# A change to a kernel

A Trainium2 kernel in raw Bass. Each change is traced through the code before it is run; then its result is given, and at the end why.

## The inputs

From the reference program:

~~~python
D_MODEL = 1024
BATCH = 1
SEQ = 512
DEPTH = 1
EPS = 1e-6
POOL_WINDOWS = (2, 4, 8, 16)
POOL_GROUPS = 4
POOL_WIDTH = D_MODEL // 2
POOL_GROUP_DIM = POOL_WIDTH // POOL_GROUPS
DN_HEADS = 8
DN_HEAD_DIM = 128
DN_WIDTH = DN_HEADS * DN_HEAD_DIM
CONV_WIDTH = 4
CHUNK = 64
PEER_HEADS = 8
N_KEYS = 128
N_EXPERTS = N_KEYS * N_KEYS
PEER_TOPK = 16
PEER_HALF = 128
PEER_QUERY_DIM = 2 * PEER_HALF
PEER_BLOCK = 64
SPLIT_POINTS = (
    POOL_WIDTH,
    POOL_WIDTH + 3 * DN_WIDTH,
    POOL_WIDTH + 4 * DN_WIDTH,
    POOL_WIDTH + 4 * DN_WIDTH + DN_HEADS,
    POOL_WIDTH + 4 * DN_WIDTH + 2 * DN_HEADS,
    POOL_WIDTH + 4 * DN_WIDTH + 2 * DN_HEADS + D_MODEL,
)
IN_COLS = POOL_WIDTH + 4 * DN_WIDTH + 2 * DN_HEADS + 2 * D_MODEL
HEAD_DIM = 64
NSA_HEADS = 8
NSA_KV_HEADS = 2
SWA_HEADS = 8
SWA_KV_HEADS = 2
CMP_BLOCK = 32
CMP_STRIDE = 16
CMP_HIDDEN = 256
SLC_BLOCK = 64
N_SELECT = 16
NSA_WINDOW = 512
SWA_WINDOW = 128
Q_BLOCK = 128
RMS_EPS = 1e-6
NEG = -1e30
def setup_inputs(seed=0):
    out = dict(first_inputs(seed))
    for name, value in second_inputs(seed + 1).items():
        if name != "x":
            out[name + "_2"] = value
    return out
def setup_inputs(seed=0):
    import zlib
    import numpy as np
    out = dict(_drawn_inputs(seed))
    spreads = {}
    factors = {'b_ada_2': 4.03, 'g_post_2': 2.67, 'pe_cmp_k_2': 64.0, 'pe_cmp_v_2': 8.0}
    for name, (base, spread) in spreads.items():
        noise = np.random.default_rng([zlib.crc32(name.encode()), seed]).standard_normal(out[name].shape)
        drawn = base * np.exp(spread * noise) if base else spread * noise
        out[name] = __import__('jax').numpy.asarray(drawn.astype(out[name].dtype))
    for name, factor in factors.items():
        out[name] = (out[name] * factor).astype(out[name].dtype)
    return out
~~~

## The kernel

This version passes the check below. Parts that the changes do not touch are left out, as marked.

~~~python
import numpy as np
import concourse.bass as bass
from concourse import mybir
from contextlib import ExitStack
D = 1024
S = 512
P = 128
KT = D // P
TT = S // P
HEADS = 8
HD = 128
TOPK = 16
RING = 8
EPS = 1e-6
EXPERTS_A = 128
GROUP = 4
# ... lines 17 to 44 left out
STREAM = {}
# ... lines 46 to 52 left out
class Steps:
    def __init__(self, sem, first, names):
        self.sem, self.at = sem, {}
        for name in first:
            self.at[0, name] = len(self.at) + 1
        for rnd in range(HEADS // 2):
            for name in names:
                if name[0] != "+":
                    self.at[rnd, name] = len(self.at) + 1
                elif rnd < HEADS // 2 - 1:
# ... lines 63 to 65 left out
def program(nc, x_in, stream, params_in, consts_in, keys_in, out):
# ... lines 67 to 75 left out
    with ExitStack() as ctx:
        def sb(name, cols, dt=f32):
            return ctx.enter_context(nc.sbuf_tensor(name, [P, cols], dt))
        def sem(name):
            return ctx.enter_context(nc.semaphore(name))
# ... lines 81 to 86 left out
        RS = sb("rstd", S)
        small = sb("small", 1024)
        work_at = -(-nc.sbuf_base // 32) * 32
        work = sb("work", 31600)
        ps = ctx.enter_context(nc.psum_tensor("ps", [P, 8, 512], f32))
# ... lines 92 to 112 left out
        XT = view(acts, 0, KT, S)
        XN = view(acts, KT * S, KT, S)
# ... lines 115 to 117 left out
            def take(self, *dims):
                v = view(self.base, self.at, *dims)
                self.at += int(np.prod(dims))
                return v
        sm = Region(small)
        w_mix, w_ffn, w_final, w_mid, w_sum, w_post = (sm.take(KT) for x in range(6))
# ... lines 124 to 152 left out
        QP = r2.take(4, S)
# ... lines 154 to 159 left out
        PICK = [nc.alloc_sbuf_tensor_at(f"pick_{z}", [P, TOPK * 512], mybir.dt.bfloat16, offset=work_at + 4 * (PICK_AT + 4096 * z))[:, :]
# ... lines 161 to 165 left out
        IDENT_H = nc.alloc_sbuf_tensor_at("ident_half", [P, P], mybir.dt.bfloat16, offset=work_at + 4 * r2.at)[:, :]
# ... lines 167 to 171 left out
        def split_at(name, base, at, *dims):
            t = nc.alloc_sbuf_tensor_at(name, [P, int(np.prod(dims))], mybir.dt.float32r, offset=base + 4 * at)
            return view(t, 0, *dims)
        XH, XL = split_at("x_hi", work_at, 0, KT, S), split_at("x_lo", work_at, 4096, KT, S)
        DH, RING_LO = split_at("down_hi", work_at, 28672, 2, 1024), split_at("ring_lo", ring_at, 0, RING, 1024)
        r3 = Region(work, 8192)
        ONE_A, ONE_B = r3.take(16, P), r3.take(16, P)
# ... lines 179 to 184 stand in the diff
        GG = view(work, 26624, 2, CD, GROUP, BLOCK_T)
        ROW = view(work, 20480, ROWS, 1024)
        YTOK = (view(work, 25600, 1024), view(work, 6144, 1024))
        Y_BACK = view(work, 4096, TU, 1024)
# ... lines 189 to 196 left out
        X_LO = split_at("xn_lo", acts_at, KT * S, KT, S)
        W_NEXT1 = split_at("w_hi_1_next", work_at, 20 * S, 1024)
        X_HI1, W_HI1 = split_at("xn_hi_1", acts_at, 0, KT, S), split_at("w_hi_1", work_at, IN_HI, 2, 1024)
        XA_HI = nc.alloc_sbuf_tensor_at("pool_hi", [P, 4 * (16 + S)], mybir.dt.float32r, offset=work_at + 4 * SIDE)[:, :]\
            .rearrange("p (g n) -> p g n", g=4)[:, :, 16:]
        XA_LO = split_at("pool_lo", work_at, SIDE + 4 * (16 + S), 4, S)
        BA_ROWS = RS[0:16, :]
        BA_HI, BA_LO = split_at("ba_hi", work_at, IN_HI + 2048, KT * 16), split_at("ba_lo", work_at, IN_HI + 2176, KT * 16)
# ... lines 205 to 208 left out
        SQ1 = view(work, 0, KT, S)
        W_NEXT2 = split_at("w_hi_2_next", work_at, r5.at + KT * S + 2048, 1024)
        Q_TURNED = view(work, r5.at + KT * S + 2048, 2, S)
        X_HI2, W_HI2 = split_at("xn_hi_2", work_at, r5.at, KT, S), split_at("w_hi_2", work_at, r5.at + KT * S, 2, 1024)
# ... lines 213 to 218 left out
        Z_HI, Z_LO = split_at("delta_hi", work_at, 0, KT, S), split_at("delta_lo", work_at, 24 * S, KT, S)
        M_HI1, W_HID = split_at("merged_hi_1", work_at, 8 * S, KT, S), split_at("w_hi_d", work_at, 16 * S, 2, 1024)
        W_NEXTD = split_at("w_hi_d_next", work_at, 20 * S, 1024)
# ... lines 222 to 227 left out
        O_HI, O_LO = split_at("attn_hi", work_at, 8 * S, 8, S), split_at("attn_lo", work_at, 0, 8, S)
        M_HI2 = split_at("merged_hi_2", work_at, 32 * S, KT, S)
        w_loaded = [sem(f"w_loaded_{s}") for s in range(RING)]
        tile_done = sem("tile_done")
        bank_free = [sem(f"bank_free_{b}") for b in range(4)]
# ... lines 233 to 235 left out
        rs_out, norm_diag, norm_bc = sem("rs_out"), sem("norm_diag"), sem("norm_bc")
        norm_sq, norm_acc, norm_sum, norm_part = sem("norm_sq"), sem("norm_acc"), sem("norm_sum"), sem("norm_part")
# ... lines 238 to 270 left out
        gate_written = sem("gate_written")
        look_hi, look_lo, look_gelu = sem("look_hi"), sem("look_lo"), sem("look_gelu")
        look_stored = [sem(f"look_stored_{p}") for p in range(2)]
        gate_loaded = [sem(f"gate_loaded_{p}") for p in range(2)]
        gelu_done, w_done, y_done, acc_done = sem("gelu_done"), sem("w_done"), sem("y_done"), sem("acc_done")
# ... lines 276 to 281 stand in the diff
        gates_loaded, gates_ready = [sem(f"gates_loaded_{t}") for t in range(8)], sem("gates_ready")
        index_ready, row_used, w_look = sem("index_ready"), sem("row_used"), sem("w_look")
        row_loaded = [sem(f"row_loaded_{b}") for b in range(ROWS)]
        value_loaded = [sem(f"value_loaded_{b}") for b in range(4)]
        w_hi = sem("w_hi")
        xn_hi, xn_lo = sem("xn_hi"), sem("xn_lo")
        tile_hi, tile_lo, ba_hi, ba_lo = sem("tile_hi"), sem("tile_lo"), sem("ba_hi"), sem("ba_lo")
# ... lines 289 to 337 left out
            return base[0] if later is None else later * base[1] + base[0]
        def pair_side(v, level, side):
            return v.rearrange("p (a s n) -> p a s n", s=2, n=2 ** level)[:, :, side, :]
        IN_TILES, DN_TILES, Q_TILES, IN2_TILES, OUT_TILES = 56, 16, 16, 41, 16
        SPLIT_BEFORE = {STREAM["w_in"]: 0, STREAM["dn_up"]: IN_TILES, STREAM["query"]: IN_TILES + DN_TILES,
# ... lines 343 to 349 stand in the diff
        X_IN, X_DELTA, X_MERGED, X_IN2, X_ATTN, X_MERGED2 = range(6)
        block = ctx.enter_context(nc.Block())
        @block.sync
        def _(sp):
            for q in range(4):
# ... lines 355 to 451 left out
            for k in range(KT):
# ... lines 453 to 456 left out
                sp.dma_start(out[:, k * S:(k + 1) * S], XT[:, k, :]).then_inc(out_written, 16)
            sp.wait_ge(out_written, 16 * KT)
        @block.gpsimd
        def _(pool):
# ... lines 461 to 469 left out
            for g in range(4):
                pool.wait_ge(bank_free[g], 1)
# ... lines 472 to 477 left out
                link(g_.tensor_tensor(RS16, RS16, XA[:, g, 16:32], ALU.subtract))
                link(g_.tensor_scalar(src[:, 16:], src[:, 16:], 1.0 / 2 ** (g + 1), None, ALU.mult))
                link(g_.tensor_tensor(XA[:, g, 16:], src[:, 16:], XA[:, g, 16:], ALU.subtract))
                link(g_.tensor_copy(XA[:, g, 16:32], RS16))
            g_.memset(RS16, 0.0).then_inc(pool_ready, 1)
            def add_squares(sq, ready, before, done):
                for k in range(1, KT - 1):
                    pool.wait_ge(ready, before + k + 1)
# ... lines 486 to 523 left out
            for d in range(KT):
                pool.wait_ge(bank_free[d % 4], (60 + d) // 4 + 1)
                g_.tensor_tensor(XN[:, d, :], GT[:, d, :], GT[:, 8 + d, :], ALU.add).then_inc(merged, 1)
# ... lines 527 to 580 left out
            for m in range(108, 113):
                pool.wait_ge(bank_free[m % 4], m // 4 + 1)
# ... lines 583 to 606 left out
            for d in range(KT):
                pool.wait_ge(bank_free[(121 + d) % 4], (121 + d) // 4 + 1)
                g_.tensor_tensor(XN[:, d, :], GT2[:, d, :], GT2[:, 8 + d, :], ALU.add).then_inc(merged, 1)
# ... lines 610 to 612 left out
            g_.tensor_tensor(XT[:, 1, :], XT[:, 1, :], ZZ[:, 1, :], ALU.add).then_inc(pool_out, 1)
            pool.wait_ge(dup_done, 64)
        @block.scalar
        def _(act):
# ... lines 617 to 621 left out
            def take(m, dst, func):
                return nc.scalar.activation(dst, ps[:, m % 4, :], func)
            def hid_high(t):
# ... lines 625 to 628 left out
                nc.scalar.activation(hid_tile(t), ring[:, n % RING, :], ACT.Copy).then_inc(tile_hi, 1)
# ... lines 630 to 636 left out
            def x_high(k, src, dst):
                nc.scalar.activation(dst[:, k, :], src[:, k, :], ACT.Copy).then_inc(xn_hi, 1)
# ... lines 639 to 653 left out
            for k in range(KT):
                act.wait_ge(norm_part, k + 1)
# ... lines 656 to 658 left out
            nc.scalar.activation(BA_HI, param("w_ba"), ACT.Copy).then_inc(ba_hi, 1)
# ... lines 660 to 662 left out
            for m in range(4):
# ... lines 664 to 666 left out
                take(m, XA[:, m, 16:], ACT.Copy).then_inc(bank_free[m % 4], 1)
            def raw_of(y, i=None):
# ... lines 669 to 672 left out
                take(4 + y, RAW[:, y % 2, 3:], ACT.Copy).then_inc(bank_free[y % 4], 1)
# ... lines 674 to 687 left out
            for u in range(8):
                act.wait_ge(tile_done, 29 + u)
                tile_high(0, 30 + u, W_HI1)
                take(28 + u, Z[:, u, :], ACT.Silu).then_inc(bank_free[u % 4], 1)
            act.wait_ge(pool_ready, 1)
            for u in range(16):
                act.wait_ge(tile_done, 37 + u)
                tile_high(0, 38 + u, W_HI1)
                take(36 + u, GT[:, u, :], ACT.Sigmoid).then_inc(bank_free[u % 4], 1)
            for g in range(4):
                act.wait_ge(pooly_done, g + 1)
                nc.scalar.activation(XA_HI[:, g, :], ps[:, 4 + g, :], ACT.Copy,
                                     scale=param("pool_scale")[:, g:g + 1]).then_inc(yt_ready, 1)
            act.wait_ge(ba_done, 1)
            nc.scalar.activation(BA_ROWS, ps[0:16, 4, :], ACT.Copy).then_inc(ba_a, 1)
# ... lines 703 to 707 left out
            link(nc.scalar.activation(sp_a, sp_a, ACT.Exp, scale=-1.0))
# ... lines 709 to 721 left out
            for r in range(HEADS // 2):
# ... lines 723 to 747 left out
                def ktok(p, h, s, b):
                    act.wait_ge(dT[p].sem, dT[p].done(r, "turn"))
                    nc.scalar.activation(four(s.kt), ps[:, b, :], ACT.Copy).then_inc(dA[p].sem, 1)
                def e(p, h, s, b):
                    act.wait_ge(dV[p].sem, dV[p].done(r, "diff"))
                    nc.scalar.activation(s.ed, s.ed, ACT.Exp, scale=-1.0)
# ... lines 754 to 757 left out
                def lts(p, h, s, b):
                    act.wait_ge(dT[p].sem, dT[p].done(r, "lt"))
                    nc.scalar.activation(four(s.df), ps[:, b + 2, :], ACT.Copy).then_inc(dA[p].sem, 1)
# ... lines 761 to 765 left out
                for l in range(1, LEVELS):
                    def x(p, h, s, b):
                        act.wait_ge(dT[p].sem, dT[p].done(r, f"x{l}"))
                        nc.scalar.activation(four(s.x), ps[:, b, :], ACT.Copy).then_inc(dA[p].sem, 1)
# ... lines 770 to 777 left out
                for c in range(TT):
                    def vn(p, h, s, b):
                        act.wait_ge(dT[p].sem, dT[p].done(r, f"v{c}"))
                        nc.scalar.activation(s.vn, ps[:, b + 1, 0:P], ACT.Copy).then_inc(dA[p].sem, 1)
# ... lines 782 to 792 left out
                def oroot(p, h, s, b):
# ... lines 794 to 796 left out
                    nc.scalar.activation(s.ors, s.oss, ACT.Sqrt, scale=1.0 / HD, bias=const("eps")[:, 0:1])\
# ... lines 798 to 804 left out
            for p0 in ADA_PART:
                last = nc.scalar.activation(ADA_ROWS[p0:p0 + 1, :].rearrange("p (b n) -> p b n", b=2),
                                            ps[p0:p0 + 1, 3:8:4, :], ACT.Copy)
            last.then_inc(ada_rows, 1)
            nq = STREAM["query"]
# ... lines 810 to 817 stand in the diff
                for later in NEXT_HIGH.get(t, ()):
                    hid_high(later)
                if t < KT:
                    act.wait_ge(merged, t + 1)
                    x_high(t, XN, M_HI1)
                else:
# ... lines 824 to 836 stand in the diff
                nc.scalar.activation(DH[:, a % 2, :], ring[:, a % RING, :], ACT.Copy).then_inc(down_hi, 1)
            for hz in range(17):
                if hz < 16:
# ... lines 840 to 847 stand in the diff
                if hz:
                    q = hz - 1
                    act.wait_ge(sc_done, q + 1)
                    if q >= 2:
                        act.wait_ge(topk_done, q - 1)
                    nc.scalar.activation(SC[:, q % 2, :, :].rearrange("p c t -> p (c t)"), ps[:, 4 + q % 4, :],
                                         ACT.Copy).then_inc(sc_ready, 1)
            nc.scalar.activation(zero_exp[:, 0:1], ea[:, 0:1], ACT.Copy).then_inc(gate_out, 4)
# ... lines 856 to 861 left out
            def look_high(t):
# ... lines 863 to 866 left out
                nc.scalar.activation(SH[:, g % 2, t % GROUP, :], ring[:, n % RING, :], ACT.Copy).then_inc(look_hi, 1)
# ... lines 868 to 875 left out
            def high_up(b, i=None):
# ... lines 877 to 879 left out
                nc.scalar.activation(UH[:, b % 4, :], ring[:, b % RING, :], ACT.Copy).then_inc(up_hi, 1)
            def high_act(b, i=None):
                act.wait_ge(prod_done, nth((b + 1, 8), i))
                nc.scalar.activation(WH[:, b % 4, :], HD_IN[:, b // GROUP % 2, b % GROUP, :], ACT.Copy).then_inc(w_hi, 1)
            for a in range(AHEAD):
# ... lines 885 to 891 left out
                for n, dst in enumerate((I1T, I2T, GTT)):
                    if a == (26, 26, 27)[n]:
                        act.wait_ge(turned, n + 1)
                        nc.scalar.activation(dst, ps[:, 4 + n, 0:LD], ACT.Copy).then_inc(turned_read, 1)
# ... lines 896 to 899 left out
            for t in range(GROUP, LOOKED):
# ... lines 901 to 904 left out
                elif g >= 0 and t % GROUP == 1:
# ... lines 906 to 911 left out
            def gate_rows(x):
                act.wait_ge(onehot_a, x + 1)
                for u in range(4 * (x % 4), 4 * (x % 4) + 4):
                    last = nc.scalar.activation(ONE_A[:, u, :], ONE_A[:, u, :], ACT.Copy, scale=GTT[:, 4 * x + u % 4:4 * x + u % 4 + 1])
                last.then_inc(gated_a, 1)
            def gate_copy(x):
# ... lines 918 to 920 left out
                nc.scalar.activation(GB[:, :, x % 16 * 4:x % 16 * 4 + 4], ps[:, 4 + x % 4, :].rearrange("p (t i) -> p i t", t=4), ACT.Copy)\
# ... lines 922 to 962 left out
            for n, (c, h) in enumerate(UP_PARTS):
                act.wait_ge(turned, 3 + n + 1)
                nc.scalar.activation(Y_BACK[:, c, h * 512:(h + 1) * 512], ps[:, up_bank(c, h), :], ACT.Copy)\
                    .then_inc(turned_read, 1)
            for d in range(KT):
                act.wait_ge(acc_done, 8 + d + 1)
                nc.scalar.activation(XN[:, d, :], XT[:, d, :], ACT.Square, scale=w_sum[:, d:d + 1]).then_inc(norm_sq, 1)
                if d < 3:
                    square(d, XT, SQ1, final_sq)
            for d in range(3, KT):
                square(d, XT, SQ1, final_sq)
            root(SUM_MID, SUM_BANK, eps_mid)
            for k in range(KT):
                act.wait_ge(norm_part, 2 * KT + k + 1)
                nc.scalar.activation(X_HI2[:, k, :], XN[:, k, :], ACT.Identity, bias=mod[:, k:k + 1]).then_inc(xn_hi, 1)
            def fill_high(t):
# ... lines 979 to 981 left out
                nc.scalar.activation(W_HI2[:, t % 2, :], ring[:, n % RING, :], ACT.Copy).then_inc(tile_hi, 1)
            for u in range(21):
# ... lines 984 to 991 left out
                take(92 + u, dst, ACT.Silu if 8 <= u < 16 else ACT.Copy).then_inc(bank_free[u % 4], 1)
            for t in range(23, 27):
                fill_high(t)
            def fill_take(f):
# ... lines 996 to 998 left out
                nc.scalar.activation(FG[:, f % 2, :], ps[:, 3, :], ACT.Copy).then_inc(fill_free, 1)
# ... lines 1000 to 1045 left out
            def out_high(t):
# ... lines 1047 to 1050 left out
                nc.scalar.activation(out_tile(t), ring[:, n % RING, :], ACT.Copy).then_inc(tile_hi, 1)
# ... lines 1052 to 1070 left out
            for t in range(OUT_TILES):
# ... lines 1072 to 1082 left out
                if t >= 8:
                    d, m = t - 8, 129 + t - 8
                    nc.scalar.activation(SQ1[:, d, :], ps[:, m % 4, :], ACT.Square).then_inc(norm_sq, 1)
                    nc.scalar.activation(ZZ[:, d, :], ps[:, m % 4, :], ACT.Copy, scale=w_post[:, d:d + 1])\
                        .then_inc(bank_free[m % 4], 1)
# ... lines 1088 to 1091 left out
        def _(dve):
# ... lines 1093 to 1103 left out
            def scaled(k, src, dst, weight, bank=SUM_BANK):
                return v.scalar_tensor_tensor(dst[:, k, :], src[:, k, :], weight[:, k:k + 1], ps[:, bank, :],
                                              ALU.mult, ALU.mult)
            def hid_low(t):
                n = nd + t
                dve.wait_ge(tile_hi, SPLIT_BEFORE[nd] + t + 1)
                v.tensor_tensor(RING_LO[:, n % RING, :], ring[:, n % RING, :], hid_tile(t).bitcast(f32),
                                ALU.subtract).then_inc(tile_lo, 1)
            def tile_low(n0, t, hi, i=None, own=None):
                n = n0 + t
                dve.wait_ge(tile_hi, nth((SPLIT_BEFORE[n0] + t + 1, 8), i))
                h = hi[:, t % 2, :] if own is None else own
                v.tensor_tensor(RING_LO[:, n % RING, :], ring[:, n % RING, :], h.bitcast(f32),
                                ALU.subtract).then_inc(tile_lo, 1)
            def x_low(j, k, src, hi, lo):
                dve.wait_ge(xn_hi, 8 * j + k + 1)
                v.tensor_tensor(lo[:, k, :], src[:, k, :], hi[:, k, :].bitcast(f32), ALU.subtract).then_inc(xn_lo, 1)
# ... lines 1121 to 1127 left out
            for k in range(1, KT):
                dve.wait_ge(norm_sq, SQ_MIX + k + 1)
# ... lines 1130 to 1132 left out
            last.then_inc(norm_acc, 1)
# ... lines 1134 to 1137 left out
            dve.wait_ge(norm_bc, SUM_MIX)
            for k in range(KT + 1):
                if k < KT:
                    scaled(k, XT, XN, w_mix).then_inc(norm_part, 1)
# ... lines 1142 to 1147 left out
            v.tensor_tensor(BA_LO, param("w_ba"), BA_HI.bitcast(f32), ALU.subtract).then_inc(ba_lo, 1)
# ... lines 1149 to 1154 left out
            with dve.Fori(0, 3) as i:
                for u in range(8):
                    tile_low(0, 6 + u, W_HI1, i)
                    raw, y = RAW[:, u % 2, :], CONV[:, u % 2, :]
                    dve.wait_ge(bank_free[u % 4], i * 2 + (u // 4 + 2))
# ... lines 1160 to 1170 left out
            for g in range(4):
                dve.wait_ge(yt_ready, g + 1)
                v.scalar_tensor_tensor(XA_LO[:, g, :], ps[:, 4 + g, :], param("pool_scale")[:, g:g + 1],
                                       XA_HI[:, g, :].bitcast(f32), ALU.mult, ALU.subtract).then_inc(ba_lo, 1)
            def gated_pool(u):
                dve.wait_ge(tile_done, 53 + u)
                for d in (2 * u, 2 * u + 1):
                    v.tensor_tensor(GT[:, d, :], GT[:, d, :], ps[:, d % 4, :], ALU.mult).then_inc(bank_free[d % 4], 1)
# ... lines 1179 to 1202 left out
            for r in range(HEADS // 2):
# ... lines 1204 to 1238 left out
                def diff(p, h, s, b):
                    dve.wait_ge(dT[p].sem, dT[p].done(r, "decay"))
                    link(v.tensor_tensor(s.df, bank(b), over(gc[:, :, h], 2, P), ALU.subtract))
# ... lines 1242 to 1250 left out
                def level0(p, h, s, b):
                    dve.wait_ge(dA[p].sem, dA[p].done(r, "lts"))
                    link(v.tensor_tensor(s.tt, s.df, over(const("block")[:, 0:P], 1, TT), ALU.mult))
                    v.tensor_tensor(s.tt, over(ident, 1, TT), s.tt, ALU.subtract).then_inc(dV[p].sem, 1)
# ... lines 1255 to 1262 left out
                for l in range(1, LEVELS):
                    def up(p, h, s, b):
                        dve.wait_ge(dT[p].sem, dT[p].done(r, f"tx{l}"))
                        dve.wait_ge(dV[p].sem, dV[p].done(r, "t" if l == 1 else f"u{l - 1}"))
                        def less(x, side, pb):
                            o = pair_side(x, l, side)
                            return v.tensor_tensor(o, o, ps[:, b + 2, pb:pb + 256].rearrange("p (a n) -> p a n", n=2 ** l),
                                                   ALU.subtract)
# ... lines 1271 to 1314 left out
            for d in range(KT):
                dve.wait_ge(tile_done, nd + d + 1)
                v.tensor_tensor(GT[:, 8 + d, :], GT[:, 8 + d, :], ps[:, d % 4, :], ALU.mult)\
                    .then_inc(bank_free[d % 4], 1)
                for later in NEXT_HIGH.get(d, ()):
                    hid_low(later)
                x_low(X_MERGED, d, XN, M_HI1, X_LO)
# ... lines 1322 to 1328 left out
            v.scalar_tensor_tensor(w_post, param("g_post"), float(np.sqrt(D)), mod[:, 16:24], ALU.mult, ALU.mult)
            dve.wait_ge(x_loaded, 16)
            nq = STREAM["query"]
            def query_low(t):
                n = nq + t
# ... lines 1334 to 1346 stand in the diff
            dve.wait_ge(norm_bc, SUM_FFN)
            for k in range(KT + 1):
                if k < KT:
                    scaled(k, XT, XN, w_ffn).then_inc(norm_part, 1)
                if k:
# ... lines 1352 to 1357 stand in the diff
                    .then_inc(down_lo, 1)
            def look_low(t):
                dve.wait_ge(look_hi, t + 1)
                hi = SH[:, t // GROUP % 2, t % GROUP, :]
                v.tensor_tensor(SL[:, t // GROUP % 2, t % GROUP, :], ring[:, (LOOK0 + t) % RING, :], hi.bitcast(f32),
                                ALU.subtract).then_inc(look_lo, 1)
# ... lines 1364 to 1378 left out
                last.then_inc(sig, 1)
            def half_pick(n):
                h, cs = n // 2, range(2) if n % 2 == 0 else range(2, TT)
                if n % 2 == 0:
                    dve.wait_ge(cand_ready, h + 1)
# ... lines 1384 to 1392 stand in the diff
                      [V1[:, c, q, :] for c in range(TT)], [i1u[:, c, q, :] for c in range(TT)], topk_done)
            low_down(2)
            for n in range(16):
                half_pick(n)
# ... lines 1397 to 1408 left out
            link(v.scalar_tensor_tensor(first, bits[1], 12.0, bits[0], ALU.subtract, ALU.max))
# ... lines 1410 to 1413 left out
            v.tensor_tensor(gtmp, TOP, TOP[:, :, :, 0:1].broadcast_to([P, TT, 8, TOPK]), ALU.subtract)\
# ... lines 1415 to 1462 left out
            def one_hots(x):
                dve.wait_ge(token_mm, 4 * x + 4)
                for one, key, ready in ((ONE_A, I1T, onehot_a), (ONE_B, I2T, onehot_b)):
                    v.tensor_tensor(one[:, 4 * (x % 4):4 * (x % 4) + 4, :], over(iota, 1, 4), over(key[:, 4 * x:4 * x + 4], 2, P),
                                    ALU.is_equal).then_inc(ready, 1)
# ... lines 1468 to 1506 left out
            def low_up(b, i=None):
                dve.wait_ge(up_hi, nth((b + 1, 8), i))
                v.tensor_tensor(UL[:, b % 4, :], ring[:, b % RING, :], UH[:, b % 4, :].bitcast(f32), ALU.subtract)\
                    .then_inc(up_lo, 1)
            def low_act(b, i=None):
                dve.wait_ge(w_hi, nth((b + 1, 8), i))
                v.tensor_tensor(WL[:, b % 4, :], HD_IN[:, b // GROUP % 2, b % GROUP, :], WH[:, b % 4, :].bitcast(f32),
                                ALU.subtract).then_inc(w_done, 1)
# ... lines 1515 to 1535 left out
            def add_square(d):
                dve.wait_ge(norm_sq, SQ_MID + d + 1)
                return v.tensor_tensor(XN[:, d, :], XN[:, d, :], XN[:, d - 1, :], ALU.add)
            for d in range(KT):
                dve.wait_ge(y_done, d + 1)
                v.tensor_tensor(XT[:, d, :], XT[:, d, :], ps[:, BACK_BANK[d], :], ALU.add).then_inc(acc_done, 1)
                if 2 <= d < KT - 1:
                    link(add_square(d - 1))
                if d == KT - 2:
                    add_square(d).then_inc(norm_acc, 1)
            dve.wait_ge(acc_done, 8 + KT)
            rstd(SUM_MID)
            dve.wait_ge(norm_bc, SUM_MID)
            for k in range(KT + 1):
                if k < KT:
                    scaled(k, XT, XN, w_mid).then_inc(norm_part, 1)
                if k:
                    dve.wait_ge(xn_hi, 8 * X_IN2 + k)
                    v.scalar_tensor_tensor(X_LO[:, k - 1, :], XN[:, k - 1, :], mod[:, k - 1:k],
                                           X_HI2[:, k - 1, :].bitcast(f32), ALU.add, ALU.subtract).then_inc(xn_lo, 1)
            def fill_low(t):
                n = in2_seq(t)
                dve.wait_ge(tile_hi, SPLIT_BEFORE[n0] + t + 1)
                v.tensor_tensor(RING_LO[:, n % RING, :], ring[:, n % RING, :], W_HI2[:, t % 2, :].bitcast(f32),
                                ALU.subtract).then_inc(tile_lo, 1)
            for t in range(3, 25):
# ... lines 1562 to 1564 left out
                if 7 <= t < 7 + KT:
                    dve.wait_ge(norm_bc, SUM_FINAL)
                    scaled(t - 7, XT, XT, w_final, FINAL_BANK).then_inc(final_part, 1)
# ... lines 1568 to 1578 left out
            def scale(u):
# ... lines 1580 to 1628 left out
            def out_low(t):
                n = no + t
                dve.wait_ge(tile_hi, SPLIT_BEFORE[no] + t + 1)
                v.tensor_tensor(RING_LO[:, n % RING, :], ring[:, n % RING, :], out_tile(t).bitcast(f32),
                                ALU.subtract).then_inc(tile_lo, 1)
# ... lines 1634 to 1655 left out
            for t in range(8):
                dve.wait_ge(tile_done, no + t + 1)
                dve.wait_ge(gates_ready, t + 1)
                for d in (2 * t, 2 * t + 1):
                    v.tensor_tensor(GT2[:, d, :], GT2[:, d, :], ps[:, (113 + d) % 4, :], ALU.mult)\
                        .then_inc(bank_free[(113 + d) % 4], 1)
# ... lines 1662 to 1669 left out
            dve.wait_ge(norm_bc, SUM_POST)
            dve.wait_ge(final_part, KT)
            def add_out(k):
                dve.wait_ge(post_mul, k + 1)
                v.tensor_tensor(XT[:, k, :], XT[:, k, :], ZZ[:, k, :], ALU.add).then_inc(dve_out, 1)
            for k in range(KT):
                dve.wait_ge(bank_free[(129 + k) % 4], (129 + k) // 4 + 1)
                v.tensor_tensor(ZZ[:, k, :], ZZ[:, k, :], ps[:, SUM_BANK, :], ALU.mult).then_inc(post_mul, 1)
# ... lines 1678 to 1681 left out
        def _(pe):
# ... lines 1683 to 1687 left out
            def project(n, m, x):
                w = weights(n)
                pe.wait_ge(bank_free[m % 4], m // 4)
# ... lines 1691 to 1693 left out
            def three(o, wh, wl, xh, xl, first, last):
                mm(o, wh, xh, first, False)
                mm(o, wh, xl, False, False)
                return mm(o, wl, xh, False, last)
            def project_split(n0, t, m, j, wh, x, i=None, own=None):
                s = (n0 + t) % RING
                pe.wait_ge(tile_lo, nth((SPLIT_BEFORE[n0] + t + 1, 8), i))
                if m >= 4:
                    pe.wait_ge(bank_free[m % 4], m // 4 if i is None else i * 2 + m // 4)
                for k in range(KT):
                    if i is None:
                        pe.wait_ge(xn_lo, 8 * j + k + 1)
                    ks = slice(k * P, (k + 1) * P)
# ... lines 1707 to 1709 left out
            def project_half_split(n0, t, m, k0):
                s = (n0 + t) % RING
                pe.wait_ge(tile_lo, SPLIT_BEFORE[n0] + t + 1)
                for o in range(2):
                    pe.wait_ge(bank_free[(m + o) % 4], (m + o) // 4)
                    for k in range(4):
                        pe.wait_ge(xn_lo, 8 * X_ATTN + k0 + k + 1)
                        ks = slice(o * 512 + k * P, o * 512 + (k + 1) * P)
# ... lines 1718 to 1720 left out
            def project_pair(n0, t, m, j, hi, x):
                for k in range(KT):
                    pe.wait_ge(xn_lo, 8 * j + k + 1)
                    ks = slice(k * P, (k + 1) * P)
                    for o in range(2):
                        if k == 0:
                            pe.wait_ge(tile_lo, SPLIT_BEFORE[n0] + t + o + 1)
                            if m >= 4:
                                pe.wait_ge(bank_free[(m + o) % 4], (m + o) // 4)
# ... lines 1730 to 1737 left out
            def sum_squares(sq, all_but_last, n, ready, squares, bank=SUM_BANK):
                pe.wait_ge(all_but_last, n)
                sum_tokens(sq, KT - 2, bank, True, False)
                pe.wait_ge(ready, squares + KT)
                sum_tokens(sq, KT - 1, bank, False, True).then_inc(norm_sum, 1)
            def spread_rstd(n, bank=SUM_BANK):
                pe.wait_ge(norm_diag, n)
                mm(ps[:, bank, :], ones, RS[:, :]).then_inc(norm_bc, 1)
            pe.wait_ge(par_loaded, 32)
            pe.wait_ge(norm_acc, 1)
            sum_tokens(XN, KT - 1, SUM_BANK, True, True).then_inc(norm_sum, 1)
# ... lines 1749 to 1762 left out
            for k in range(KT):
                ks = slice(k * 16, (k + 1) * 16)
                last = three(ps[0:16, 4, :], BA_HI[:, ks], BA_LO[:, ks], X_HI1[:, k, :], X_LO[:, k, :], k == 0, k == KT - 1)
            last.then_inc(ba_done, 1)
            def pool_up(u):
                n, m = STREAM["pool_up"] + u, 52 + 2 * u
                pe.wait_ge(tile_lo, SPLIT_BEFORE[0] + n + 1)
                for o in range(2):
                    pe.wait_ge(bank_free[(m + o) % 4], (m + o) // 4)
                    for k in range(4):
                        pe.wait_ge(ba_lo, k + 2)
                        ks = slice(o * 512 + k * P, o * 512 + (k + 1) * P)
                        last = three(ps[:, (m + o) % 4, :], W_HI1[:, n % 2, ks], RING_LO[:, n % RING, ks], XA_HI[:, k, :],
# ... lines 1776 to 1800 left out
            for b in (2, 3):
                pe.wait_ge(bank_free[b], 15)
# ... lines 1803 to 1901 left out
                project_split(STREAM["dn_up"], u, 60 + u, X_DELTA, None, (Z_HI, Z_LO), own=hid_tile(u))
            for j in range(KT):
                last = mm(ps[:, ADA_BANK, 3 * j:3 * j + 3], ADA_ROWS[0:65, j * P:(j + 1) * P], ident[0:65, 0:65:32])
            last.then_inc(ada_turned, 1)
# ... lines 1906 to 1935 stand in the diff
                pe.wait_ge(bank_free[(76 + q) % 4], (76 + q) // 4 + 1)
                if q >= 4:
                    pe.wait_ge(sc_ready, q - 3)
                for c in range(TT):
                    last = mm(ps[:, 4 + q % 4, c * P:(c + 1) * P], QP[:, q % 4, c * P:(c + 1) * P], keys[:, q, :])
                last.then_inc(sc_done, 1)
            for b in range(2):
                pe.wait_ge(bank_free[b], 23)
            def hidden(a, i=None):
# ... lines 1945 to 1948 left out
                for k in range(KT):
                    ks = slice(k * P, (k + 1) * P)
                    last = three(ps[:, a % 2, 0:cols], DH[:, a % 2, ks], RING_LO[:, a % RING, ks], XH[:, k, 0:cols],
                                 XL[:, k, 0:cols], k == 0, k == KT - 1)
                last.then_inc(tile_done, 1)
            def look_values(g):
# ... lines 1955 to 1958 left out
                for k in range(KT):
                    ks = slice(k * P, (k + 1) * P)
                    last = three(o, XH[:, k, ND:S], XL[:, k, ND:S], SH[:, g % 2, :, ks], SL[:, g % 2, :, ks], k == 0, k == KT - 1)
# ... lines 1962 to 1997 left out
            def expert_part(b, c, h):
                cs, hs = slice(c * P, (c + 1) * P), slice(h * 512, (h + 1) * 512)
                return three(ps[:, up_bank(c, h), :], WH[:, b % 4, cs], WL[:, b % 4, cs], UH[:, b % 4, hs], UL[:, b % 4, hs],
# ... lines 2001 to 2029 left out
            for n, (c, h) in enumerate(UP_PARTS):
# ... lines 2031 to 2035 left out
                for d in {2: (0, 1, 2, 3), 3: (4, 5, 6, 7)}.get(n, ()):
                    back(d)
            sum_squares(XN, norm_acc, 3, norm_sq, SQ_MID)
            spread_rstd(SUM_MID)
            n0 = STREAM["w_in_2"]
            project_pair(n0, 0, 92, X_IN2, (W_HI2[:, 0, :], W_HI2[:, 1, :]), (X_HI2, X_LO))
            sum_squares(SQ1, final_acc, 1, final_sq, 0, FINAL_BANK)
            for t in range(2, 21):
                project_split(n0, t, 92 + t, X_IN2, W_HI2, (X_HI2, X_LO), own=W_NEXT2 if t == 2 else None)
                if t == 4:
                    spread_rstd(SUM_FINAL, FINAL_BANK)
            filled = [0]
            def fill(n):
                for x in range(filled[0], filled[0] + n):
                    f, k = divmod(x, KT)
                    t, s = 25 + f, fill_seq(f) % RING
                    if k == 0:
                        pe.wait_ge(tile_lo, SPLIT_BEFORE[n0] + t + 1)
                        if f:
                            pe.wait_ge(fill_free, f)
                        else:
                            pe.wait_ge(bank_free[3], 28)
                    ks = slice(k * P, (k + 1) * P)
                    last = three(ps[:, 3, :], W_HI2[:, t % 2, ks], RING_LO[:, s, ks], X_HI2[:, k, :], X_LO[:, k, :],
# ... lines 2060 to 2064 left out
            for j in range(4):
                t, n = 21 + j, STREAM["v_tok"] + j
                pe.wait_ge(tile_lo, SPLIT_BEFORE[n0] + t + 1)
                for c in range(TT):
                    cs = slice(c * P, (c + 1) * P)
                    for k in range(2):
                        ws = slice(k * 512, k * 512 + 408)
                        last = three(ps[:, 4 + c, 0:408], X_HI2[:, 2 * j + k, cs], X_LO[:, 2 * j + k, cs],
# ... lines 2073 to 2088 left out
            for b in range(4):
                pe.wait_ge(bank_free[b], (113 - b + 3) // 4)
# ... lines 2091 to 2252 left out
    both = np.stack([one["peer_keys_1"], one["peer_keys_2"]], axis=1)
# ... lines 2254 to 2270 left out
~~~

## The check

Each version is built for the chip and then run in the instruction-level simulator with its race detector on. The run must end, and the outputs must be finite and agree with the reference within bounds. A version can fail by a data race, a semaphore race, a deadlock, NaN or inf, wrong values, a read of memory that it has not written, or a refusal by the build. The simulator fills memory that was never written with NaN and refuses most reads of bytes that still belong to an earlier tile.

## Change 1, to the kernel above

~~~diff
--- before.py
+++ after.py
@@ -179,6 +179,8 @@
         GB = r3.take(EXPERTS_A, BLOCK_T)
         SH, SL = split_at("look_hi", work_at, 12288, 2, GROUP, 1024), split_at("look_lo", work_at, 20480, 2, GROUP, 1024)
         W_NEXTQ = split_at("w_hi_q_next", work_at, PICK_AT + 6144, 1024)
+        W_LASTQ = split_at("w_hi_q_last", work_at, 44 * S, 1024)
+        RAW_HI, RAW_LO = split_at("raw_hi", work_at, 48 * S, KT, S), split_at("raw_lo", work_at, 24 * S, KT, S)
         UH, UL = split_at("up_hi", work_at, 8192, 4, 1024), split_at("up_lo", work_at, 12288, 4, 1024)
         WH, WL = split_at("act_hi", work_at, 16384, 4, LD), split_at("act_lo", work_at, 16384 + 4 * LD, 4, LD)
         HD_IN = view(work, 18432, 2, GROUP, LD)
@@ -276,6 +278,7 @@
         hidden_stored = [sem(f"hidden_stored_{p}") for p in range(2)]
         hidden_loaded = [sem(f"hidden_loaded_{p}") for p in range(2)]
         x_hi, x_lo, prod_done = (sem(n) for n in ("x_hi", "x_lo", "prod_done"))
+        raw_hi, raw_lo, rs_spread = sem("raw_hi"), sem("raw_lo"), sem("rs_spread")
         down_hi, down_lo, up_hi, up_lo = (sem(n) for n in ("down_hi", "down_lo", "up_hi", "up_lo"))
         ada_read = sem("ada_read")
         fill_free, gates_stored = sem("fill_free"), [sem(f"gates_stored_{b}") for b in range(2)]
@@ -343,7 +346,7 @@
                         STREAM["w_in_2"]: IN_TILES + DN_TILES + Q_TILES,
                         STREAM["o_nsa"]: IN_TILES + DN_TILES + Q_TILES + IN2_TILES}
         def query_tile(t):
-            return W_NEXTQ if t == 2 else DH[:, t % 2, :]
+            return W_NEXTQ if t == 2 else W_LASTQ if t == 3 else DH[:, t % 2, :]
         SUM_BANK, FINAL_BANK = 7, 6
         SQ_MIX, SQ_FFN, SQ_MID, SQ_POST = (KT * x for x in range(4))
         SUM_MIX, SUM_FFN, SUM_MID, SUM_FINAL, SUM_POST = range(1, 6)
@@ -810,8 +813,8 @@
             def query_high(t):
                 n = nq + t
                 act.wait_ge(w_loaded[n % RING], 16 * (n // RING + 1))
-                if t >= 3:
-                    act.wait_ge(tile_done, n - 1)
+                if t >= 4:
+                    act.wait_ge(tile_done, n - 3 if t < 6 else n - 1)
                 nc.scalar.activation(query_tile(t), ring[:, n % RING, :], ACT.Copy).then_inc(tile_hi, 1)
             for t in range(DN_TILES):
                 act.wait_ge(tile_done, nd + t + 1)
@@ -824,13 +827,16 @@
                     d = t - KT
                     act.wait_ge(bank_free[d % 4], (68 + d) // 4 + 1)
                     square(d, XT, SQ1, norm_sq)
-                for q in {13: (0,), 14: (1, 2)}.get(t, ()):
+                    nc.scalar.activation(RAW_HI[:, d, :], XT[:, d, :], ACT.Copy, scale=w_ffn[:, d:d + 1]).then_inc(raw_hi, 1)
+                for q in {13: (0, 1), 14: (2, 3)}.get(t, ()):
                     query_high(q)
             act.dma_start(keys.rearrange("p a b -> p (a b)"), keys_in).then_inc(keys_loaded, 16)
             root(SUM_FFN, SUM_BANK, eps_norm)
             for k in range(KT):
                 act.wait_ge(norm_part, KT + k + 1)
                 nc.scalar.activation(XH[:, k, :], XN[:, k, :], ACT.Copy).then_inc(x_hi, 1)
+                if k == 0:
+                    nc.scalar.activation(RS[:, :], ps[:, SUM_BANK, :], ACT.Copy).then_inc(rs_spread, 1)
             def high_down(a):
                 act.wait_ge(w_loaded[a % RING], 16 * (down_seq(a) // RING + 1))
                 act.wait_ge(tile_done, down_seq(a - 2) + 1)
@@ -840,8 +846,11 @@
                     act.wait_ge(tile_done, STREAM["query"] + hz + 1)
                     if hz >= 4:
                         act.wait_ge(sc_done, hz - 3)
-                    take(76 + hz, QP[:, hz % 4, :], ACT.Copy).then_inc(bank_free[hz % 4], 1)
-                    if 1 <= hz < 14:
+                    if hz >= 2:
+                        take(76 + hz, QP[:, hz % 4, :], ACT.Copy).then_inc(bank_free[hz % 4], 1)
+                    if hz < 2:
+                        query_high(hz + 4)
+                    elif 4 <= hz < 14:
                         query_high(hz + 2)
                     elif hz >= 14:
                         high_down(hz - 14)
@@ -1334,13 +1343,20 @@
                 dve.wait_ge(tile_hi, SPLIT_BEFORE[nq] + t + 1)
                 v.tensor_tensor(RING_LO[:, n % RING, :], ring[:, n % RING, :], query_tile(t).bitcast(f32),
                                 ALU.subtract).then_inc(tile_lo, 1)
+            def raw_low(d):
+                dve.wait_ge(raw_hi, d + 1)
+                v.scalar_tensor_tensor(RAW_LO[:, d, :], XT[:, d, :], w_ffn[:, d:d + 1], RAW_HI[:, d, :].bitcast(f32),
+                                       ALU.mult, ALU.subtract).then_inc(raw_lo, 1)
             for d in range(KT):
                 for later in NEXT_HIGH.get(8 + d, ()):
                     hid_low(later)
                 dve.wait_ge(tile_done, STREAM["mix_out"] + d + 1)
                 v.tensor_tensor(XT[:, d, :], XT[:, d, :], ps[:, d % 4, :], ALU.add).then_inc(bank_free[d % 4], 1)
-                for q in {5: (0,), 6: (1, 2)}.get(d, ()):
+                if d:
+                    raw_low(d - 1)
+                for q in {5: (0, 1), 6: (2, 3)}.get(d, ()):
                     query_low(q)
+            raw_low(KT - 1)
             for b in range(4):
                 dve.wait_ge(bank_free[b], 19)
             rstd(SUM_FFN)
@@ -1352,6 +1368,10 @@
                     dve.wait_ge(x_hi, k)
                     v.tensor_tensor(XL[:, k - 1, :], XN[:, k - 1, :], XH[:, k - 1, :].bitcast(f32), ALU.subtract)\
                         .then_inc(x_lo, 1)
+            dve.wait_ge(rs_spread, 1)
+            for o in range(2):
+                dve.wait_ge(tile_done, nq + o + 1)
+                v.tensor_tensor(QP[:, o, :], RS[:, :], ps[:, o, :], ALU.mult).then_inc(bank_free[o], 1)
             def low_down(a):
                 dve.wait_ge(down_hi, a + 1)
                 v.tensor_tensor(RING_LO[:, a % RING, :], ring[:, a % RING, :], DH[:, a % 2, :].bitcast(f32), ALU.subtract)\
@@ -1384,9 +1404,9 @@
                 top16([CAND[:, c, 0:112] for c in cs], [CAND2[:, c, 0:112] for c in cs],
                       [TOP[:, c, h, :] for c in cs], [posu[:, c, h, :] for c in cs], cand_used)
             for q in range(16):
-                if q < 13:
-                    query_low(q + 3)
-                elif q < 15:
+                if q < 12:
+                    query_low(q + 4)
+                elif 13 <= q < 15:
                     low_down(q - 13)
                 dve.wait_ge(sc_ready, q + 1)
                 top16([SC[:, q % 2, c, :] for c in range(TT)], [SC2[:, c, :] for c in range(TT)],
@@ -1906,30 +1926,36 @@
             project_pair(STREAM["dn_up"], 8, 68, X_MERGED, (hid_tile(8), hid_tile(9)), (M_HI1, X_LO))
             for u in range(10, 16):
                 project_split(STREAM["dn_up"], u, 60 + u, X_MERGED, None, (M_HI1, X_LO), own=hid_tile(u))
-            sum_squares(SQ1, norm_acc, 2, norm_sq, SQ_FFN)
-            spread_rstd(SUM_FFN)
             pe.wait_ge(ada_read, 1)
-            for b in range(2):
-                pe.wait_ge(bank_free[b], 19)
             nq = STREAM["query"]
-            for k in range(KT):
-                pe.wait_ge(x_lo, k + 1)
+            def query_pair(t, ready, hi, lo, k):
+                pe.wait_ge(ready, k + 1)
                 ks = slice(k * P, (k + 1) * P)
-                for o in range(2):
+                for o in range(t, t + 2):
                     if k == 0:
                         pe.wait_ge(tile_lo, SPLIT_BEFORE[nq] + o + 1)
-                    last = three(ps[:, o, :], query_tile(o)[:, ks], RING_LO[:, (nq + o) % RING, ks], XH[:, k, :], XL[:, k, :],
+                        pe.wait_ge(bank_free[o], 19)
+                    last = three(ps[:, o, :], query_tile(o)[:, ks], RING_LO[:, (nq + o) % RING, ks], hi[:, k, :], lo[:, k, :],
                                  k == 0, k == KT - 1)
                     if k == KT - 1:
                         last.then_inc(tile_done, 1)
+            for k in range(KT):
+                query_pair(0, raw_lo, RAW_HI, RAW_LO, k)
+                if k == 1:
+                    sum_squares(SQ1, norm_acc, 2, norm_sq, SQ_FFN)
+                if k == 3:
+                    spread_rstd(SUM_FFN)
+            for k in range(KT):
+                query_pair(2, x_lo, XH, XL, k)
             pe.wait_ge(keys_loaded, 16)
             for hz in range(1, 17):
-                if 1 < hz < 16:
-                    pe.wait_ge(tile_lo, SPLIT_BEFORE[nq] + hz + 1)
-                    pe.wait_ge(bank_free[hz % 4], (76 + hz) // 4)
+                t = hz + 1
+                if 4 <= t < 16:
+                    pe.wait_ge(tile_lo, SPLIT_BEFORE[nq] + t + 1)
+                    pe.wait_ge(bank_free[t % 4], (76 + t) // 4)
                     for k in range(KT):
                         ks = slice(k * P, (k + 1) * P)
-                        last = three(ps[:, hz % 4, :], query_tile(hz)[:, ks], RING_LO[:, (nq + hz) % RING, ks], XH[:, k, :],
+                        last = three(ps[:, t % 4, :], query_tile(t)[:, ks], RING_LO[:, (nq + t) % RING, ks], XH[:, k, :],
                                      XL[:, k, :], k == 0, k == KT - 1)
                     last.then_inc(tile_done, 1)
                 q = hz - 1
~~~

### Trace

1. Hunks in diff order.
 - Views on `work`: `W_LASTQ` at 44*S, `RAW_HI` at 48*S, `RAW_LO` at 24*S.
 - Semaphores `raw_hi`, `raw_lo`, `rs_spread`.
 - `query_tile(3)` moves from DH[1] to `W_LASTQ`.
 - ScalarE: `query_high` waits change, a RAW_HI copy per d, tiles 0,1 then 2,3 prepared early, an RS copy from bank 7, and QP[0], QP[1] no longer taken.
 - VectorE: `raw_low`, query_low two by two, products into QP[0:2], lookahead 4 instead of 3.
 - PE: query tiles 0,1 run on RAW operands in banks 0,1. The sum and spread move inside them. Tiles 2,3 run as a second pair, and later tiles are shifted one trip.

2. Extents in words.
 - W_LASTQ is 22528..23552, RAW_HI is 24576..28672, RAW_LO is 12288..16384.
 - DH is 28672..30720, so RAW_HI ends exactly where DH begins, and `work` has 31600.
 - XH is 0..4096 and XL is 4096..8192, so both are clear of RAW. SQ1 and XH share 0..4096. M_HI1 is 4096..8192.
 - Z_LO is also 12288..16384, read by the dn_up tiles on X_DELTA. The first raw_low follows `tile_done` for mix_out 0, after those tiles, so that reuse closes.
 - The offsets of QP, GT, PICK_AT and the far hid tiles are left out, so overlap with them stays undecided.

3. Arithmetic. Is a late scale valid? XN is XT*w_ffn*rstd, with rstd per token (the column), so it factors out of the sum over features. RAW_HI = round(XT*w_ffn), and RAW_LO is the same product minus RAW_HI. QP = RS * ps, and RS then holds all partitions of ps bank 7, the spread rstd. `QP[:, o, :]` has one PSUM input and one SBUF input, which the Trainium skill's PSUM page allows. The value is right.

4. RAW chain, d=0: VectorE adds into XT[0] and increments bank_free[0]. ScalarE waits for (68+0)//4+1 = 18, squares, copies, and raw_hi becomes 1. VectorE at d=1 runs `raw_low(0)`. At d=4 the threshold is 19. The last is `raw_low(7)`, waiting raw_hi 8, and ScalarE needs only the add at d=7, already issued. No cycle.

5. Weight tiles. At t=14 ScalarE prepares tiles 2,3. Ring slot nq+3 was last held by nd+11, and `tile_done` has reached nd+15. VectorE at d=6 has waited for nd+15 too, so RING_LO is free. DH reuse:
 - t=4 waits n-3 = nq+1, which is tile 0 done.
 - t=5 waits nq+2, tile 1 done.
 - t=6 waits nq+5, tile 4 done.
 - t=15 waits nq+14, tile 13 done.
 Each names the right previous tenant. High tiles 4,5 come at hz 0,1 and 6..15 at hz 4..13, and tile 3 no longer uses DH[1].

6. PE start. Pair 0 takes raw_lo 1,2, then sum_squares waits norm_acc 2 and norm_sq, whose squares need no query result. After k=3, spread_rstd waits norm_diag. VectorE reaches rstd after raw_low(7) and bank_free 19, neither needing PE past mix_out. Bank 7 differs from banks 0,1, so the nested group does not clear their bits. The `bank_free[o]` waits of 19 cover all four banks, and `ada_read` stays ahead of them.

7. First shared use of XH: it overlaps SQ1, but norm_bc follows both sum matmuls, norm_part follows norm_bc, and only then is XH written. XL overlays M_HI1, whose readers finished with tile nd+15. Closed.

8. Trips.
 - VectorE waits rs_spread and tile_done nq+1, nq+2, then raises bank_free[0] and [1] to 20. ScalarE raises [2],[3] to 20 at hz 2,3.
 - PE hz=1 runs score 0 after bank_free[0] = 20. hz=3 runs tile 4, needing query_low(4) at q=0, fed by query_high(4) at hz=0, and bank_free[0] >= 20.
 - Middle, q=6: query_low(10) needs ScalarE hz=8, which waits for tile 8. PE does that at hz=7 with tile_lo from q=4. ScalarE's earlier score 6 needs topk_done 5, already reached.
 - Last: q=11 gives tile 15 from hz=13, PE hz=14 consumes it, q=12 does none, and q=13,14 do low_down 0,1 as before.
 No deadlock. Each bank_free value has one increment source, ordered after the previous phase.

9. QP[0] is written after tile 0 finishes while tile 1 may still read RAW slice 7. Does QP lie over that slice? The QP offset is left out, so nothing can be asserted.

10. RS. The diagonal in RS was read by the PE spread before norm_bc, hence before ScalarE overwrites it. VectorE waits rs_spread. PE's score 3 writes bank 7 only after bank_free[0] 20, itself behind rs_spread. Both write hazards close.

11. Bank 7 read by two engines: ScalarE's RS copy comes after XH[0], while VectorE's `scaled(1...)` also reads ps[7]. VectorE issues scaled(1), then waits x_hi 1, subtracts, then scaled(2). Nothing orders the RS copy against scaled(1) or scaled(2). The Trainium skill's PSUM page counts read against read in one bank and quadrant as a collision. It is a real exposure on silicon. No data conflict exists, and both only read. In time, XH[0] covers most of scaled(1) and the subtraction covers most of the RS copy, so any overlap is short. Whether the check flags two reads is not shown.

12. w_ffn is now read by ScalarE too. Its writer is in left-out lines; if that is VectorE before the add loop, bank_free covers it.

13. Weighing: counts, slots and order all close. Riskiest is the RS copy of bank 7 beside `scaled`. Its write hazards close, but its read overlap does not. Hidden offsets add a lesser risk. A pass is narrowly the likelier forecast, with a bank conflict as the alternative.

Verdict before the run: it passes the check (chance of passing: 60 in 100).

### Result

The version failed with a data race.

~~~text
PsumBankConflict: PSUM bank conflict (core 0): Activation READ(ps) and the earlier DVE READ(ps) both use PSUM bank 7, partitions 0-31, and nothing orders them: the earlier instruction is DVE instruction #612 and engine Activation is only synchronized with DVE instructions through #611.
Prior Instruction I-8930 : DVE TensorScalarPtr out=[dt.float32@acts_set+4608:[[8192, 128], [1, 512]]] in=[dt.float32@acts_set+512:[[8192, 128], [1, 512]], dt.float32@small_set+9:[[1024, 128], [1, 1]], dt.float32@ps_set+3584:[[4096, 128], [1, 512]]] op0=AluOpType.mult reverse0=False op1=AluOpType.mult reverse1=False apply_transpose=False is_tensor_scalar_addr=False is_scalar_tensor_tensor=True is_tensor_tensor_scan=False negate_second_output=False  update:S[norm_part]++1
Current Instruction I-4650 : ACT Activation out=[dt.float32@rstd_set:[[512, 128], [1, 512]]] in=[dt.float32@ps_set+3584:[[4096, 128], [1, 512]], 0, 1, 0] func=ActivationFunctionType.Copy  update:S[rs_spread]++1
~~~

## Trying a fix

Step 11 found this: the output `acts_set+4608` and weight `small_set+9` identify DVE #612 as `scaled(1)`, while `norm_part` covers ScalarE's `rs_spread` copy only through #611. The copy must follow all eight `scaled` reads of bank 7; the last `norm_part` wait supplies that.

~~~diff
--- before.py
+++ after.py
@@ -836,5 +836,5 @@
                 act.wait_ge(norm_part, KT + k + 1)
                 nc.scalar.activation(XH[:, k, :], XN[:, k, :], ACT.Copy).then_inc(x_hi, 1)
-                if k == 0:
+                if k == KT - 1:
                     nc.scalar.activation(RS[:, :], ps[:, SUM_BANK, :], ACT.Copy).then_inc(rs_spread, 1)
             def high_down(a):
~~~

At k = 7 ScalarE has waited for `norm_part` 16, raised by `scaled(7)`, so all bank 7 reads by VectorE precede the copy. The x_hi chain needs no `rs_spread`, and VectorE waits for it only afterwards, so no cycle forms. Score 3 still writes bank 7 after the copy. No count or space changes. The remaining risk is a hidden overlap of the RAW views, `W_LASTQ` or `QP` with live data. Chance of passing: 76 in 100.

The patched version passed the check.

The pass confirms that `norm_part` 16 puts the copy after `scaled(7)`, which cures the conflict; the patched version was not run on a chip. The cause's "The copy must follow all eight `scaled` reads" is too strong: ordering the copy before all eight would also separate the reads. The late scale stays. The copy gives up its place beside the loop, so the products of query tiles 0 and 1 wait for it after `XH[7]`.

## Why change 1 failed

The deciding rule is in the message, and the Trainium skill's PSUM page agrees: two engines on one bank and quadrant at once collide, reads against reads included. Before the change, the printed ScalarE lines of this loop read `XN` in SBUF, so `scaled` had bank 7 to itself there.

By the skill page, an actual overlap on a chip raises `PSUM_COLLISION` and mostly corrupts the readers' data. Nothing in the failing version prevents the overlap, though whether it occurs in time was not run.

The trace in hindsight. Step 11 found the exact hazard, "Nothing orders the RS copy against scaled(1) or scaled(2)", then weakened it with a timing estimate and "Whether the check flags two reads is not shown". The printed check lists a data race among its failures without naming a PSUM bank conflict, and the result shows that it counts this one as such. "In time, XH[0] covers most of scaled(1)" orders nothing.

Its remark "No data conflict exists, and both only read" also misleads, since colliding readers mostly get wrong data. Step 13's "counts, slots and order all close" is false for the order of these reads, and it ranked a pass above an unclosed fault. The printed `act.wait_ge(norm_part, KT + k + 1)` before the copy covers only `scaled(0)` at k = 0, and VectorE waits for `rs_spread` only after its loop, so `scaled(1)` is left free beside the copy. That was visible before the run.

Step 11 was right about `scaled(2)` too: the x_hi wait before it needs only `XH[0]`, which precedes the copy. The patched version orders both reads, and the later ones, by the last `norm_part` wait.

To carry over. When a change adds an access to a PSUM bank that another engine also reads or writes, find what orders the two. If the other access is in a loop, check every trip, including the trip issued ahead of the handshake. Treat an unordered pair of accesses by two engines in one bank and quadrant as a fault, two reads included, whatever the estimated timing.
